# A change to a kernel

A Trainium2 kernel in raw Bass. Each change is traced through the code before it is run; then its result is given, and at the end why.

## The inputs

From the reference program:

~~~python
D_MODEL = 1024
BATCH = 1
SEQ = 512
DEPTH = 1
DEC_BATCH = 8
DEC_SEQ = 8
PAST_LEN = 4096
PAGE_SIZE = 128
D_MIX = D_MODEL
D_A = D_MIX // 2
D_B = D_MIX - D_A
GROUP_DIM = 64
N_GROUPS_A = D_A // GROUP_DIM
N_GROUPS_B = D_B // GROUP_DIM
CONV_A = 3
CONV_B = 31
IN_COLS = 3 * D_A + 2 * D_B
N_EXPERT_GROUPS = 4
EXPERTS_PER_GROUP = 8
N_EXPERTS = N_EXPERT_GROUPS * EXPERTS_PER_GROUP
TOP_K_FINE = 2
D_EXPERT = D_MODEL // 4
RMS_EPS = 1e-6
LN_EPS = 1e-5
kernel_name = "hymba_conv_hier_moe_step"
_drawn_inputs = setup_inputs
def setup_inputs(seed: int = 0) -> dict:
    key = jax.random.key(seed)
    ks = jax.random.split(key, 24)
    f32 = jnp.float32
    nrm = lambda k, shape, s: jax.random.normal(k, shape, f32) * s
    return {
        "x_prompt": nrm(ks[0], (BATCH, SEQ, D_MODEL), 1.0),
        "x_sample": nrm(ks[1], (DEC_BATCH, DEC_SEQ, D_MODEL), 1.0),
        "state_conv_a": nrm(ks[2], (DEPTH, DEC_BATCH, CONV_A - 1, D_A), 1.0),
        "state_conv_b": nrm(ks[3], (DEPTH, DEC_BATCH, CONV_B - 1, D_B), 1.0),
        "g_mix": 1.0 + nrm(ks[4], (DEPTH, D_MODEL), 0.02),
        "w_in": nrm(ks[5], (DEPTH, D_MODEL, IN_COLS), D_MODEL ** -0.5),
        "conv_a_w": nrm(ks[6], (DEPTH, CONV_A, D_A), CONV_A ** -0.5),
        "conv_b_w": nrm(ks[7], (DEPTH, CONV_B, D_B), CONV_B ** -0.5),
        "conv_b_bias": nrm(ks[8], (DEPTH, D_B), 0.02),
        "ln_g": 1.0 + nrm(ks[9], (DEPTH, D_B), 0.02),
        "ln_b": nrm(ks[10], (DEPTH, D_B), 0.02),
        "w_out": nrm(ks[11], (DEPTH, D_MIX, D_MODEL), D_MIX ** -0.5),
        "g_ffn": 1.0 + nrm(ks[12], (DEPTH, D_MODEL), 0.02),
        "w_coarse": nrm(ks[13], (DEPTH, D_MODEL, N_EXPERT_GROUPS), D_MODEL ** -0.5),
        "b_coarse": nrm(ks[14], (DEPTH, N_EXPERT_GROUPS), 0.01),
        "w_fine": nrm(ks[15], (DEPTH, N_EXPERT_GROUPS, D_MODEL, EXPERTS_PER_GROUP), D_MODEL ** -0.5),
        "b_fine": nrm(ks[16], (DEPTH, N_EXPERT_GROUPS, EXPERTS_PER_GROUP), 0.01),
        "w_gate": nrm(ks[17], (DEPTH, N_EXPERTS, D_MODEL, D_EXPERT), D_MODEL ** -0.5),
        "w_up": nrm(ks[18], (DEPTH, N_EXPERTS, D_MODEL, D_EXPERT), D_MODEL ** -0.5),
        "w_down": nrm(ks[19], (DEPTH, N_EXPERTS, D_EXPERT, D_MODEL), D_EXPERT ** -0.5),
        "g_final": 1.0 + nrm(ks[20], (D_MODEL,), 0.02),
    }
def setup_inputs(seed=0):
    import zlib
    import numpy as np
    out = dict(_drawn_inputs(seed))
    spreads = {}
    factors = {'conv_b_bias': 3.144,
     'ln_g': 8.981,
     'ln_b': 3.759,
     'b_coarse': 11.549,
     'b_fine': 13.663,
     'g_final': 25.722,
     'g_ffn': 3.09}
    for name, (base, spread) in spreads.items():
        noise = np.random.default_rng([zlib.crc32(name.encode()), seed]).standard_normal(out[name].shape)
        drawn = base * np.exp(spread * noise) if base else spread * noise
        out[name] = __import__('jax').numpy.asarray(drawn.astype(out[name].dtype))
    for name, factor in factors.items():
        out[name] = (out[name] * factor).astype(out[name].dtype)
    return out
~~~

## The kernel

This version passes the check below. Parts that the changes do not touch are left out, as marked.

~~~python
import concourse.bass as bass
from concourse import mybir
from contextlib import ExitStack
D = 1024
P = 128
KC = D // P
SEQ = 512
NS, SL = 8, 8
NTOK = SEQ + NS * SL
NT = (NTOK + P - 1) // P
TROWS = [min(P, NTOK - t * P) for t in range(NT)]
CUT = [slice(0, 2 * P), slice(2 * P, NTOK)]
LEN = [2 * P, NTOK - 2 * P]
DA = 512
CC = DA // P
KA, KB = 3, 31
HA, HB = KA - 1, KB - 1
UA = HA + SEQ + NS * (HA + SL)
UB = HB + SEQ + NS * (HB + SL)
SA, SB = HA + SEQ, HB + SEQ
WA, WB = HA + SL, HB + SL
NG, EG = 4, 8
NE = NG * EG
F = 256
T = 64
NSLOT = 6
WR = 2 * NG + NE
NEVER = -3.0e38
NPAIR = NE // 2
NBLK = NPAIR + NE + (2 * NTOK - NE * (T // 2 + 1)) // T
NIDX = NBLK + 4
PAD = 2048
QR = NS * HB // 2
XN_DVE = 4
RMS_EPS, LN_EPS = 1e-6, 1e-5
def build_step(nc, a, out):
    fp32, bf16, fp16 = mybir.dt.float32, mybir.dt.bfloat16, mybir.dt.float16
    i32, u32 = mybir.dt.int32, mybir.dt.uint32
    ALU = mybir.AluOpType
    ACT = mybir.ActivationFunctionType
    AX = mybir.AxisListType
    y_prompt, y_sample, na_p, nb_p, na_s, nb_s = out
    ctx = ExitStack()
    with ctx:
        def sb(name, shape, dt=fp32):
            return ctx.enter_context(nc.sbuf_tensor(name, shape, dt))
        def sem(name):
            return ctx.enter_context(nc.semaphore(name))
        h2_dram = nc.dram_tensor("h2_rows", (NTOK, D), fp32, kind="Internal").ap()
        y_dram = nc.dram_tensor("y_rows", (2 * NTOK, D), fp32, kind="Internal").ap()
        y_half = y_dram.rearrange("r (h d) -> (r h) d", h=2)
        PART = KC * F
        RX = sb("region_x", [P, NT * D])
        RH = sb("region_h", [P, NT * D])
        RW = sb("region_w", [P, 5 * KC * DA])
# ... lines 56 to 60 left out
        hT = RH[:, 0:KC * NTOK].rearrange("p (k n) -> p k n", k=KC)
        x1 = RH[:, :].rearrange("p (t d) -> p t d", t=NT)
        SEC = KC * DA
        sec = {n: RW[:, i * SEC:(i + 1) * SEC].rearrange("p (k n) -> p k n", k=KC)
               for i, n in enumerate(["vb", "gb", "c", "va", "b"])}
        w_out_sb = RW[:, 0:2 * SEC].rearrange("p (k n) -> p k n", k=KC)
        places = [(SLOT0, 0, SLOT0, 2 * PART),
# ... lines 68 to 86 left out
        gffn = ub_t[:, 0:D]
        gfin = ub_t[:, 0:D]
        stage = [RX[0:T, 0:D], RX[T:P, 0:D]]
        xT = z_t[:, 2 * PART:2 * PART + KC * T].rearrange("p (k n) -> p k n", k=KC)
        yblk = [ua_t[:, 3 * P + b * D // 2:3 * P + (b + 1) * D // 2] for b in range(2)]
        sg_m = ua_t[:, 0:P]
        hid = ua_t[:, P:2 * P]
        hidT = ua_t[:, 2 * P:3 * P]
        yg = [[(SLOT0 if k == 0 else RW)[:, t * D:(t + 1) * D] for t in range(NT)] for k in range(2)]
        ident = sb("ident", [P, P])
        lnmean = sb("lnmean", [P, P])
        before = sb("before", [P, P], bf16)
        onesb = sb("onesb", [P, P], bf16)
        pst = sb("pst", [P, DA])
        prow = pst[0:KB + KA + 3, :]
        grow = sb("grow", [2 * KC, P])
        par = sb("par", [P, CC * (KB + KA + 3)])
        gains = sb("gains", [P, 2 * KC])
        gmix, gffn_k = gains[:, 0:KC], gains[:, KC:2 * KC]
        sa_rows = sb("sa_rows", [NS * HA, DA])
        sb_rows = sb("sb_rows", [P, 2 * DA])
        st_b = sb_rows
        xrow = sb_rows[0:T, :]
        st_p = pst
        hist_b = sb("hist_b", [P, CC * NS * HB])[:, :].rearrange("p (c n) -> p c n", c=CC)
        hist_a = sb("hist_a", [P, CC * NS * HA])[:, :].rearrange("p (c n) -> p c n", c=CC)
        wr = sb("wr", [P, KC * WR])
        rbias = sb("rbias", [P, WR])
        small = sb("small", [P, 64])
        lg = sb("lg", [P, NT * WR])
        RTW = 900
        rt = sb("rt", [P, RTW])
        rti = sb("rti", [P, 160], i32)
        rtu = sb("rtu", [P, 32 + 8 * NT], u32)
        maskb = sb("maskb", [P, NT * NE], bf16)
        gidx = sb("gidx", [T, NIDX], u32)
        sidx = sb("sidx", [P, NIDX], u32)
        gcol = sb("gcol", [T, 2], u32)
        scol = sb("scol", [P, 2], u32)
        bound = sb("bound", [1, NE + 4], i32)
        PAIRS, ODD, LASTP = NE + 1, NE + 2, NE + 3
        eps_rms, eps_ln = small[:, 60:61], small[:, 61:62]
        carry = sb("carry", [P, 4])[:, :]
        NCON = 22 + 2 * CC
        NP = KB + KA + 3
        parv = par[:, :].rearrange("p (c n) -> p c n", c=CC)
        def wB(c, j):
            return parv[:, c, j:j + 1]
        def wA(c, j):
            return parv[:, c, KB + j:KB + j + 1]
        ps = [ctx.enter_context(nc.psum_tensor(f"bank{i}", [P, 512], fp32)) for i in range(8)]
# ... lines 138 to 150 left out
        s_sq1 = sem("s_sq1")
        s_rms1, s_rms2, s_rms3, s_lnsd = sem("s_rms1"), sem("s_rms2"), sem("s_rms3"), sem("s_lnsd")
        s_xn = sem("s_xn")
        s_xT = sem("s_xT")
# ... lines 155 to 200 left out
        s_gi = sem("s_gi")
        s_si = sem("s_si")
        s_stage = sem("s_stage")
        s_gath = [sem(f"s_gath{b}") for b in range(2)]
        s_xt_ps = sem("s_xt_ps")
        s_xt = sem("s_xt")
        s_gu = sem("s_gu")
        s_silu = sem("s_silu")
        s_hid = sem("s_hid")
        s_hT_ps = sem("s_hT_ps")
        s_hidT = sem("s_hidT")
        s_down = sem("s_down")
        s_yc = sem("s_yc")
        s_ysc = [sem(f"s_ysc{b}") for b in range(2)]
        s_mv = sem("s_mv")
        s_wexp = [[sem(f"s_wexp{i}_{n}") for n in ("gate", "up", "down")] for i in range(NSLOT)]
        s_yg = [[sem(f"s_yg{k}_{t}") for t in range(NT)] for k in range(2)]
        s_sq3 = sem("s_sq3")
        s_fin1, s_fin = sem("s_fin1"), sem("s_fin")
        s_rstd3, s_scaled = sem("s_rstd3"), sem("s_scaled")
        s_norm = [sem(f"s_norm{t}") for t in range(NT)]
        s_out = sem("s_out")
        at = [0]
        def col(n):
            at[0] += n
            return rt[:, at[0] - n:at[0]]
        iota32, iotaq, rplace = col(NE), col(NBLK), col(P)
        iota16, groupof = col(NPAIR), col(NE)
        row_f = col(2 * NT)
        halfp = col(1)
        pgr, ngm, w12 = col(NT), col(NT), col(2 * NT)
        sbase = col(NE)
        pfx = [col(16 + NE), col(16 + NE)]
        pick2 = col(4 * NE)
        v8 = col(8 * NT)
        e4, barred, masked, dlt = col(NG * NT), col(NE), col(NE), col(NT)
        mark = col(2)
        low32, sgn, sgnq, lower = col(2 * NT), col(2 * NT), col(2 * NT), col(2 * NT)
# ... lines 239 to 242 left out
        def coli(n):
            ati[0] += n
            return rti[:, ati[0] - n:ati[0]]
# ... lines 246 to 254 left out
        def two(v, t):
            return v[:, 2 * t:2 * t + 2]
        def ranks(t):
            bank = 6 + min(t, NT - 1) % 2
            return ps[bank][:, 64 + t * NE:64 + (t + 1) * NE]
        def place_rows(engine, t):
            for i in (2 * t, 2 * t + 1):
                ins = engine.tensor_scalar(ohr[:, i, :], rplace, rplf[:, i:i + 1], row_f[:, i:i + 1],
                                           ALU.is_equal, ALU.mult)
            return ins
        lgv = lg[:, :].rearrange("p (t n) -> p t n", t=NT)
        wrv = wr[:, :].rearrange("p (k n) -> p k n", k=KC)
        def sample(ap, start, width, lo, n):
            return ap[:, start:start + NS * width].rearrange("p (s w) -> p s w", s=NS)[:, :, lo:lo + n]
        block = ctx.enter_context(nc.Block())
        @block.sync
        def _(sp):
            xp, xs = a["x_prompt"][0], a["x_sample"].rearrange("s l d -> (s l) d")
            def rows_of(t):
                return xp[t * P:(t + 1) * P, :] if t < NT - 1 else xs[:, :]
            def load_x(t):
                sp.dma_start(x_in[0:TROWS[t], t, :], rows_of(t)).then_inc(s_x[t], 16)
            cols = {"b": 0, "c": 1, "va": 2, "vb": 3, "gb": 4}
            w_in = a["w_in"][0].rearrange("(k p) n -> p k n", p=P)
            def load_vb(lo, hi, done):
                sp.dma_start(sec["vb"][:, lo:hi, :], w_in[:, lo:hi, cols["vb"] * DA:(cols["vb"] + 1) * DA]).then_inc(done, 16)
            for t in range(2):
                load_x(t)
# ... lines 283 to 302 left out
            def load_part(i, part, e):
                dst = slot_dn[i] if part == 2 else slot_gu[i][:, part * PART:(part + 1) * PART]
                sp.dma_start(dst, parts[part][:, bass.ds(e, 1), :].rearrange("p e n -> p (e n)"))\
                  .then_inc(s_wexp[i][part], 16)
            def load_expert(i, e):
                for part in range(3):
                    load_part(i, part, e)
# ... lines 310 to 321 left out
            for t in range(NT):
                sp.dma_start(x1[0:TROWS[t], t, :], rows_of(t)).then_inc(s_xr, 16)
            sp.wait_ge(s_cb, 1)
            load_part(0, 2, 0)
# ... lines 326 to 343 left out
            def reload(it, i):
                last = sp.value_load(bound[0:1, bass.ds(it * NSLOT + (i + 1 - NSLOT), 1)],
                                     min_val=1, max_val=NBLK)
                for part in range(3):
                    if part == 0:
                        sp.wait_ge(s_gu, last)
                    if part == 2:
                        sp.wait_ge(s_down, last)
                    load_part(i, part, it * NSLOT + i)
# ... lines 353 to 358 left out
            odd = sp.value_load(bound[0:1, ODD:ODD + 1], min_val=0, max_val=1)
            sp.wait_ge(s_ysc[1], pairs * 16)
            sp.wait_ge(s_ysc[0], (pairs + odd) * 16)
            for t in range(NT):
                for k in range(2):
                    sp.dma_start(yg[k][t][0:TROWS[t], :], y_dram[k * NTOK + t * P:k * NTOK + t * P + TROWS[t], :])\
                      .then_inc(s_yg[k][t], 16)
            for t in range(NT):
                dst = y_prompt[0, t * P:(t + 1) * P, :] if t < NT - 1 else y_sample.rearrange("s l d -> (s l) d")
                sp.wait_ge(s_norm[t], 1)
                sp.dma_start(dst, x1[0:TROWS[t], t, :]).then_inc(s_out, 16)
            sp.wait_ge(s_hout, 16 * 5)
            sp.wait_ge(s_out, 16 * NT)
        @block.scalar
        def _(act):
            def rms(at, n, t, squared, done):
                act.wait_ge(squared, t + 1)
                nc.scalar.activation(small[0:n, at + 24 + t:at + 25 + t], small[0:n, at + t:at + t + 1], ACT.Sqrt,
                                     scale=1.0 / D, bias=eps_rms[0:n, :]).then_inc(done, 1)
            for i, name in enumerate(("g_mix", "g_ffn")):
                act.dma_start(grow[i * KC:(i + 1) * KC, :], a[name][0].rearrange("(k p) -> k p", p=P)).then_inc(s_gmix, 16)
# ... lines 380 to 382 left out
            for t in range(NT):
# ... lines 384 to 387 left out
                nc.scalar.activation(sqj[0:n, :], x_in[0:n, t, :], ACT.Square,
                                     accum_out=small[0:n, t:t + 1]).then_inc(s_sq1, 1)
                rms(0, n, t, s_sq1, s_rms1)
            for t in range(XN_DVE, NT):
# ... lines 392 to 396 left out
            def evac(i, bank, dst, func):
                act.wait_ge(s_chunk, i + 1)
                for j in range(2):
                    ins = nc.scalar.activation(dst[:, CUT[j]], ps[2 * bank + j][:, 0:LEN[j]], func)
                ins.then_inc(s_evac, 1)
# ... lines 402 to 419 left out
            for c in range(CC):
# ... lines 421 to 424 left out
                if c == 1:
                    act.wait_ge(s_hist, 3)
                    nc.scalar.activation(st_p[0:HB, :], ps[6][0:HB, :], ACT.Copy)
                    nc.scalar.activation(st_b[0:QR, 0:DA], ps[7][0:QR, :], ACT.Copy).then_inc(s_histc, 1)
                if c == 3:
                    act.wait_ge(s_var, 1)
                    for j in range(2):
                        nc.scalar.activation(rs[:, CUT[j]], ps[6 + j][:, 0:LEN[j]], ACT.Sqrt, bias=eps_ln).then_inc(s_lnsd, 1)
                if c:
                    act.wait_ge(s_za, c)
                evac(2 * CC + 3 * c + 2, 2, st[4], ACT.Copy)
                if c == 1:
                    act.wait_ge(s_hist, 4)
                    nc.scalar.activation(st_b[0:QR, DA:2 * DA], ps[6][0:QR, :], ACT.Copy).then_inc(s_histc, 1)
                if c == 2:
                    for k in range(CC):
                        act.wait_ge(s_dev, k + 1)
                        nc.scalar.activation(sq[:, k, :], z[:, CC + k, :], ACT.Square).then_inc(s_sqb, 1)
            for j in range(2):
                for k in range(CC):
                    act.wait_ge(s_zn, j * CC + k + 1)
                    nc.scalar.activation(z[:, CC + k, CUT[j]], z[:, CC + k, CUT[j]], ACT.Silu,
                                         scale=parv[:, k, KB + KA + 1:KB + KA + 2],
                                         bias=parv[:, k, KB + KA + 2:KB + KA + 3]).then_inc(s_zb, 1)
            act.wait_ge(s_var, 1)
            act.dma_start(gffn, a["g_ffn"].to_broadcast([P, D])).then_inc(s_gf, 16)
            for t in range(NT):
                n = TROWS[t]
                act.wait_ge(s_x1, 2 * t + 2)
                if t >= 2:
                    act.wait_ge(s_h2d[t % 2], 16 * (t // 2))
                nc.scalar.activation(h2[0:n, t % 2, :], x1[0:n, t, :], ACT.Square,
                                     accum_out=small[0:n, 8 + t:9 + t]).then_inc(s_sq2, 1)
                rms(8, n, t, s_sq2, s_rms2)
                if t:
                    act.wait_ge(s_lg, t)
                for j in range(2):
                    act.wait_ge(s_x1t, 2 * t + j + 1)
                    nc.scalar.activation(x1T[:, 4 * j:4 * j + 4, 0:n],
                                         ps[4 + j][:, 0:4 * n].rearrange("p (k n) -> p k n", k=4), ACT.Copy)\
                      .then_inc(s_x1T, 1)
                act.wait_ge(s_h2, t + 1)
                act.dma_start(h2_dram[t * P:t * P + n, :], h2[0:n, t % 2, :]).then_inc(s_h2d[t % 2], 16)
            act.wait_ge(s_histc, 4)
            act.dma_start(gfin, a["g_final"].rearrange("(l d) -> l d", l=1).to_broadcast([P, D])).then_inc(s_gfin, 16)
            act.dma_start(nb_p[0, 0], st_p[0:HB, :]).then_inc(s_hout, 16)
            act.dma_start(na_s[0].rearrange("s j c -> (s j) c"), st_p[32:32 + NS * HA, :]).then_inc(s_hout, 16)
# ... lines 472 to 478 left out
            act.wait_ge(s_tab, 1)
            pairs = act.value_load(bound[0:1, PAIRS:PAIRS + 1], min_val=NPAIR // 2, max_val=NBLK // 2)
            odd = act.value_load(bound[0:1, ODD:ODD + 1], min_val=0, max_val=1)
            def tokens_out(n):
                act.wait_ge(s_xt_ps, n)
                nc.scalar.activation(xT[:, :, :].rearrange("p k n -> p (k n)"), ps[0][:, :], ACT.Copy).then_inc(s_xt, 1)
            def block_of(q, b):
                act.wait_ge(s_gu, q * 2 + (b + 1))
                nc.scalar.activation(sg_m, ps[1][:, 0:P], ACT.Silu).then_inc(s_silu, 1)
                tokens_out(q * 2 + (b + 2))
                act.wait_ge(s_down, q * 2 + (b + 1))
                if not isinstance(q, int):
                    act.wait_ge(s_ysc[b], q * 16)
                nc.scalar.activation(yblk[b], ps[3][:, :], ACT.Copy).then_inc(s_yc, 1)
            tokens_out(1)
            for b in range(2):
                block_of(0, b)
            with act.Fori(1, pairs) as q:
                for b in range(2):
                    block_of(q, b)
            with act.If(odd > 0):
                block_of(pairs, 0)
            nc.scalar.activation(small[:, 62:63], eps_rms, ACT.Sqrt)
            for t in range(NT):
                n = TROWS[t]
                act.wait_ge(s_fin, t + 1)
                nc.scalar.activation(yg[0][t][0:n, :], x1[0:n, t, :], ACT.Square,
                                     accum_out=small[0:n, 16 + t:17 + t]).then_inc(s_sq3, 1)
                rms(16, n, t, s_sq3, s_rms3)
                if t < NT - 1:
                    act.wait_ge(s_rstd3, t + 1)
                    nc.scalar.activation(x1[0:n, t, :], x1[0:n, t, :], ACT.Copy,
                                         scale=small[0:n, 40 + t:41 + t]).then_inc(s_scaled, 1)
        @block.gpsimd
        def _(pool):
            pool.memset(eps_rms, RMS_EPS).then_inc(s_eps, 1)
            pool.memset(ident[:, :], 0.0).then_inc(s_const0, 1)
            pool.memset(before[:, :], 1.0).then_inc(s_const0, 1)
            pool.memset(lnmean[:, :], 1.0 / DA).then_inc(s_const, 1)
            pool.memset(onesb[:, :], 1.0).then_inc(s_const, 1)
            for c in range(CC):
                pool.memset(ub[:, c, 0:HB], 0.0).then_inc(s_const, 1)
                pool.memset(ua[:, c, 0:HA], 0.0).then_inc(s_const, 1)
            pool.memset(lg[:, :], 0.0).then_inc(s_const, 1)
            pool.memset(rbias[:, NG:2 * NG], NEVER).then_inc(s_const, 1)
            pool.memset(wrv[:, :, NG:2 * NG], 0.0).then_inc(s_const, 1)
            pool.memset(carry, 0.0).then_inc(s_const, 1)
            pool.memset(nbi[:, 0:16], 0).then_inc(s_const, 1)
            for v in pfx:
                pool.memset(v[:, 0:16], 0.0).then_inc(s_const, 1)
            pool.memset(bound[0:1, 0:1], 0).then_inc(s_const, 1)
            pool.memset(gidx[:, NBLK:NIDX], PAD).then_inc(s_const, 1)
            pool.memset(eps_ln, LN_EPS).then_inc(s_const, 1)
            H = T // 4
            halves = rplace.rearrange("p (k h a b) -> p k h a b", k=2, h=2, a=H)
            rows_lower, rows_upper = halves[:, :, 0, :, :], halves[:, :, 1, :, :]
            for v, pat, base, mul in ((iota32, [[1, NE]], 0, 0), (iotaq, [[1, NBLK]], 1, 0),
# ... lines 536 to 540 left out
                pool.iota(v, pattern=pat, base=base, channel_multiplier=mul,
                          allow_small_or_imprecise_dtypes=True).then_inc(s_const, 1)
            pool.wait_ge(s_const0, 2)
            pool.affine_select(out=ident[:, :], in_=ident[:, :], compare_op=ALU.not_equal, fill=1.0,
                               base=0, pattern=[[-1, P]], channel_multiplier=1).then_inc(s_const, 1)
            pool.affine_select(out=before[:, :], in_=before[:, :], compare_op=ALU.is_gt, fill=0.0,
# ... lines 547 to 562 left out
            for c in range(CC):
# ... lines 564 to 572 left out
                if c:
                    pool.wait_ge(s_za, c)
                pool.tensor_scalar(tA[:, 0:n3], ua[:, c, 0:n3], wA(c, 0), None, ALU.mult).then_inc(s_pa, 1)
                pool.tensor_scalar(tB[:, 0:n3], ua[:, c, 1:1 + n3], wA(c, 1), None, ALU.mult).then_inc(s_pa, 1)
                pool.wait_ge(s_pa, base + 2)
                pool.tensor_tensor(tA[:, 0:n3], tA[:, 0:n3], tB[:, 0:n3], ALU.add).then_inc(s_pa, 1)
                pool.wait_ge(s_pa, base + 3)
                pool.tensor_scalar(tB[:, 0:n3], ua[:, c, 2:2 + n3], wA(c, 2), None, ALU.mult).then_inc(s_pa, 1)
                pool.wait_ge(s_pa, base + 4)
                pool.tensor_tensor(tA[:, 0:n3], tA[:, 0:n3], tB[:, 0:n3], ALU.add).then_inc(s_pa, 1)
# ... lines 583 to 592 left out
            pool.memset(RX[:, 0:D], 0.0).then_inc(s_stage, 1)
            pool.wait_ge(s_tab, 1)
            pool.wait_ge(s_stage, 1)
            for i in range(2):
                pool.wait_ge(s_h2d[i], 16 * ((NT + 1 - i) // 2))
            def fetch(b, rows):
                pool.indirect_dma_start(stage[b], None, h2_dram[:, :],
                                        bass.IndirectOffsetOnAxis(ap=rows, axis=0),
                                        bounds_check=NTOK - 1, oob_is_err=False).then_inc(s_gath[b], 16)
            for b in range(2):
                fetch(b, gidx[:, b:b + 1])
            pairs = pool.value_load(bound[0:1, PAIRS:PAIRS + 1], min_val=NPAIR // 2, max_val=NBLK // 2)
            odd = pool.value_load(bound[0:1, ODD:ODD + 1], min_val=0, max_val=1)
            def gather(g, b):
                pool.tensor_copy(gcol[:, b:b + 1], gidx[:, bass.ds(g, 1)]).then_inc(s_gi, 1)
                pool.wait_ge(s_gi, g - 1)
                pool.tensor_tensor(carry[:, 0:1], carry[:, 1:2], carry[:, 1:2], ALU.add)
                fetch(b, gcol[:, b:b + 1])
            def scatter(g, b):
                pool.wait_ge(s_yc, g + 2)
                pool.tensor_copy(scol[:, b:b + 1], sidx[:, bass.ds(g, 1)]).then_inc(s_si, 1)
                pool.wait_ge(s_si, g + 1)
                pool.tensor_tensor(carry[:, 2:3], carry[:, 1:2], carry[:, 1:2], ALU.add)
                pool.indirect_dma_start(y_half, bass.IndirectOffsetOnAxis(ap=scol[:, b:b + 1], axis=0),
                                        yblk[b], None,
                                        bounds_check=4 * NTOK - 1, oob_is_err=False).then_inc(s_ysc[b], 16)
            for g in range(2, 4):
                pool.wait_ge(s_mv, g - 1)
                gather(g, g % 2)
            with pool.Fori(0, pairs) as h:
                for b in range(2):
                    pool.wait_ge(s_mv, h * 2 + (b + 3))
                    gather(h * 2 + (b + 4), b)
                    scatter(h * 2 + b, b)
            with pool.If(odd > 0):
                scatter(pairs * 2, 0)
            for t in range(NT - 1):
                pool.wait_ge(s_scaled, t + 1)
                pool.tensor_tensor(x1[:, t, :], x1[:, t, :], gfin, ALU.mult).then_inc(s_norm[t], 1)
        @block.vector
        def _(dve):
            done = [0]
            def link(ins):
                done[0] += 1
                ins.then_inc(s_dve, 1)
                dve.wait_ge(s_dve, done[0])
            dve.wait_ge(s_const, NCON)
            nc.vector.tensor_copy(row_f, rowi)
            link(nc.vector.tensor_scalar(nblki, parti, T.bit_length() - 1, None, ALU.arith_shift_right))
            link(nc.vector.tensor_copy(halfp, nblki))
            def rstd(at, n, t):
                c = small[0:n, at + 24 + t:at + 25 + t]
                link(nc.vector.reciprocal(c, c))
            def gain_in(t):
                n = TROWS[t]
                dve.wait_ge(s_xT, t + 1)
                for j in range(2):
                    ins = nc.vector.tensor_tensor(hT[:, 4 * j:4 * j + 4, t * P:t * P + n],
                                                  ps[4 + 2 * (t % 2) + j][:, 0:4 * n].rearrange("p (k n) -> p k n", k=4),
                                                  gmix[:, 4 * j:4 * j + 4].unsqueeze(2).to_broadcast([P, 4, n]), ALU.mult)
                ins.then_inc(s_hT, 1)
            def norm_in(t):
                n = TROWS[t]
                dve.wait_ge(s_rms1, t + 1)
                if t >= XN_DVE:
                    c = small[0:n, 24 + t:25 + t]
                    nc.vector.reciprocal(c, c).then_inc(s_rstd1, 1)
                    return
                rstd(0, n, t)
                if t >= 2:
                    dve.wait_ge(s_xT, t - 1)
                nc.vector.tensor_scalar(xn[0:n, t % 2, :], x_in[0:n, t, :], small[0:n, 24 + t:25 + t], None,
                                        ALU.mult).then_inc(s_xn, 1)
            norm_in(0)
# ... lines 667 to 679 left out
            def conv(ins):
                done_conv[0] += 1
                ins.then_inc(s_conv, 1)
                return done_conv[0]
# ... lines 684 to 713 left out
            def add_chunks(v, ready):
                for k in (0, 2):
                    ready(k + 2)
                    ins = nc.vector.tensor_tensor(sq[:, k, :], v(k), v(k + 1), ALU.add)
                link(ins)
                return nc.vector.tensor_tensor(sq[:, 0, :], sq[:, 0, :], sq[:, 2, :], ALU.add)
            add_chunks(lambda k: z[:, CC + k, :], lambda k: None).then_inc(s_cb, 1)
            dve.wait_ge(s_mu, 1)
            for k in range(CC):
# ... lines 723 to 735 left out
            def logits(t):
                n = TROWS[t]
                dve.wait_ge(s_lg, t + 1)
                nc.vector.scalar_tensor_tensor(out=lgv[0:n, t, :], in0=ps[6 + t % 2][0:n, 0:WR], scalar=small[0:n, 32 + t:33 + t],
                                               in1=rbias[0:n, :], op0=ALU.mult, op1=ALU.add).then_inc(s_lgc, 1)
# ... lines 741 to 764 left out
            def some(v, t, k):
                return v[:, 2 * t:2 * (t + k)]
            def rank_sum(t, at=0):
                return nc.vector.tensor_tensor(pick2[:, at * 2 * NE:(at + 1) * 2 * NE].rearrange("p (k e) -> p k e", k=2),
                                               ohe[:, 2 * t:2 * t + 2, :],
                                               ranks(t).unsqueeze(1).to_broadcast([P, 2, NE]), ALU.mult)
            def rank_of(t, k=1):
                return nc.vector.tensor_reduce(some(rankf, t, k),
                                               pick2[:, 0:2 * k * NE].rearrange("p (k e) -> p k e", e=NE), AX.X, ALU.add)
            def split(t, k=1):
                nc.vector.tensor_scalar(some(qrel, t, k), some(ranki, t, k), T.bit_length() - 1, None, ALU.arith_shift_right)
                return nc.vector.tensor_scalar(some(rpl, t, k), some(ranki, t, k), T - 1, None, ALU.bitwise_and)
            def shifted(t, k=1):
                return nc.vector.tensor_scalar(some(ranki, t, k), some(rankf, t, k), float(T // 2), None, ALU.add)
            def halve(t, k=1):
                nc.vector.tensor_tensor(some(sgnq, t, k), some(qrel, t, k), some(sgn, t, k), ALU.mult)
                return nc.vector.scalar_tensor_tensor(out=some(lower, t, k), in0=some(qrel, t, k), scalar=0.0,
                                                      in1=some(low32, t, k), op0=ALU.is_equal, op1=ALU.mult)
            def placed(t, k=1):
                return nc.vector.tensor_tensor(some(rplf, t, k), some(rpl, t, k), some(lower, t, k), ALU.subtract)
            def place(t):
                dve.wait_ge(s_rank, t + 1)
                rank_sum(t).then_inc(s_ranked, 1)
                dve.wait_ge(s_ranked, t + 1)
                link(rank_of(t))
                link(shifted(t))
                link(split(t))
                link(halve(t))
                placed(t).then_inc(s_place, 1)
# ... lines 794 to 849 left out
            for t in (NT - 2, NT - 1):
                place_rows(nc.vector, t).then_inc(s_placel, 1)
            nc.vector.tensor_scalar(bound[0:1, PAIRS:PAIRS + 1], nblki[0:1, :], 1, None, ALU.arith_shift_right)
            nc.vector.tensor_scalar(bound[0:1, ODD:ODD + 1], nblki[0:1, :], 1, None, ALU.bitwise_and)
            link(nc.vector.tensor_scalar(pairi[0:1, :], nblki[0:1, :], 1, None, ALU.arith_shift_right))
            nc.vector.tensor_scalar(bound[0:1, LASTP:LASTP + 1], pairi[0:1, :], -1, None, ALU.add)
            dve.wait_ge(s_inv, 1)
            nc.vector.tensor_scalar(vge[0:T, :], ps[0][0:T, 0:NBLK], float(PAD - NTOK), -float(NTOK), ALU.is_le, ALU.mult)
            link(nc.vector.tensor_scalar(vrow, ps[0][:, 0:NBLK], -1.0, float(PAD), ALU.mult, ALU.add))
            nc.vector.tensor_scalar(sidx[:, 0:NBLK], vrow, 2.0, halfp, ALU.mult, ALU.add)
            link(nc.vector.tensor_tensor(gidx[:, 0:NBLK], vrow[0:T, :], vge[0:T, :], ALU.add))
            nc.vector.memset(mark[:, 0:1], 1.0).then_inc(s_yc, 1)
            nc.vector.memset(mark[:, 1:2], 1.0).then_inc(s_tab, 1)
            dve.wait_ge(s_ex, 2)
            link(nc.vector.tensor_reduce(pgr, e4.rearrange("p (t g) -> p t g", g=NG), AX.X, ALU.add))
            link(nc.vector.tensor_scalar(ngm, dlt, 1.0, None, ALU.add))
            link(nc.vector.tensor_tensor(pgr, pgr, ngm, ALU.mult))
            link(nc.vector.reciprocal(w12[:, 0:NT], pgr))
            link(nc.vector.tensor_tensor(w12[:, NT:2 * NT], w12[:, 0:NT], dlt, ALU.mult))
            dve.wait_ge(s_tab, 1)
            pairs = dve.value_load(bound[0:1, PAIRS:PAIRS + 1], min_val=NPAIR // 2, max_val=NBLK // 2)
            odd = dve.value_load(bound[0:1, ODD:ODD + 1], min_val=0, max_val=1)
            def move(q, b):
                dve.wait_ge(s_gath[b], q * 16 + 16)
                if not isinstance(q, int) or b:
                    dve.wait_ge(s_xt_ps, q * 2 + b)
                nc.vector.tensor_copy(xrow.rearrange("r (k p) -> r k p", k=KC),
                                      stage[b].rearrange("r (p k) -> r k p", k=KC)).then_inc(s_mv, 1)
            def block_of(q, b):
                dve.wait_ge(s_silu, q * 2 + (b + 1))
                nc.vector.tensor_tensor(hid, sg_m, ps[1][:, P:2 * P], ALU.mult).then_inc(s_hid, 1)
                dve.wait_ge(s_hT_ps, q * 2 + (b + 1))
                nc.vector.tensor_copy(hidT, ps[2][:, 0:P]).then_inc(s_hidT, 1)
                move(q + 1, b)
            dve.wait_ge(s_hout, 16 * 5)
            move(0, 0)
            move(0, 1)
            with nc.vector.Fori(0, pairs) as q:
                for b in range(2):
                    block_of(q, b)
            with nc.vector.If(odd > 0):
                block_of(pairs, 0)
            dve.wait_ge(s_gfin, 16)
            def rstd_out(t):
                c = small[0:TROWS[t], 40 + t:41 + t]
                dve.wait_ge(s_rms3, t + 1)
                nc.vector.reciprocal(c, c).then_inc(s_rstd3, 1)
            for t in range(NT):
                n = TROWS[t]
                xt = x1[0:n, t, :]
                for k in range(2):
                    dve.wait_ge(s_yg[k][t], 16)
                    ins = nc.vector.scalar_tensor_tensor(out=xt, in0=yg[k][t][0:n, :],
                                                         scalar=w12[0:n, k * NT + t:k * NT + t + 1],
                                                         in1=xt, op0=ALU.mult, op1=ALU.add)
                    if k == 0:
                        ins.then_inc(s_fin1, 1)
                        if t:
                            rstd_out(t - 1)
                        dve.wait_ge(s_fin1, t + 1)
                ins.then_inc(s_fin, 1)
            rstd_out(NT - 1)
            dve.wait_ge(s_rstd3, NT)
            nc.vector.scalar_tensor_tensor(out=xt, in0=xt, scalar=small[0:n, 40 + t:41 + t], in1=gfin[0:n, :],
                                           op0=ALU.mult, op1=ALU.mult).then_inc(s_norm[t], 1)
        @block.tensor
        def _(pe):
            mm = nc.tensor.matmul
            tr = nc.tensor.transpose
            pe.wait_ge(s_const, NCON)
            def keep_busy(n, bank=5):
                for _ in range(n):
                    mm(ps[bank][:, :], onesb[:, :], ident[:, :].bitcast(bf16)[:, 0:2 * P].unsqueeze(1)
                       .to_broadcast([P, 2, 2 * P]), start=True, stop=True)
            keep_busy(8, 3)
            pe.wait_ge(s_gmix, 32)
            tr(ps[0][:, 0:2 * KC], grow[:, :], ident[0:2 * KC, 0:2 * KC]).then_inc(s_gT, 1)
            def params():
                pe.wait_ge(s_par, 16 * 8)
                for c in range(CC):
                    for i in range(2):
                        at = (c % 2) * NS * HB + i * QR
                        tr(ps[2 + c // 2][:, at:at + QR], sb_rows[0:QR, i * DA + c * P:i * DA + (c + 1) * P], ident[0:QR, 0:QR])
                pe.wait_ge(s_hT, NT - 1)
                for c in range(CC):
                    cs = slice(c * P, (c + 1) * P)
                    tr(ps[6][:, c * NP:(c + 1) * NP], prow[:, cs], ident[0:NP, 0:NP])
                    ins = tr(ps[6][:, 256 + c * NS * HA:256 + (c + 1) * NS * HA], sa_rows[:, cs], ident[0:NS * HA, 0:NS * HA])
                ins.then_inc(s_pT, 1)
            def x_transpose(t):
                n = TROWS[t]
                pe.wait_ge(s_xn, t + 1)
                if t >= 2:
                    pe.wait_ge(s_hT, t - 1)
                for k in range(KC):
                    ins = tr(ps[4 + 2 * (t % 2) + k // 4][:, (k % 4) * n:(k % 4 + 1) * n], xn[0:n, t % 2, k * P:(k + 1) * P],
                             ident[0:n, 0:n])
                ins.then_inc(s_xT, 1)
            def half_chunk(name, c, bank, j, ks):
                for k in ks:
                    ins = mm(ps[2 * bank + j][:, 0:LEN[j]], sec[name][:, k, c * P:(c + 1) * P],
                             hT[:, k, CUT[j]], start=(k == 0), stop=(k == KC - 1))
                return ins
            def chunk(name, c, bank):
                for k in range(KC):
                    for j in range(2):
                        ins = mm(ps[2 * bank + j][:, 0:LEN[j]], sec[name][:, k, c * P:(c + 1) * P],
                                 hT[:, k, CUT[j]], start=(k == 0), stop=(k == KC - 1))
                ins.then_inc(s_chunk, 1)
# ... lines 959 to 978 left out
            def rows_out(bank, n, src):
                for c in range(CC):
                    ins = tr(ps[bank][0:n, c * P:(c + 1) * P], src(c), ident[:, :])
                ins.then_inc(s_hist, 1)
# ... lines 983 to 1029 left out
            def x1_transpose(t):
                n = TROWS[t]
                if t == 0:
                    pe.wait_ge(s_evac, 5 * CC)
                for j in range(2):
                    pe.wait_ge(s_x1, 2 * t + j + 1)
                    if t:
                        pe.wait_ge(s_x1T, 2 * t + j - 1)
                    for k in range(4 * j, 4 * j + 4):
                        ins = tr(ps[4 + j][:, (k % 4) * n:(k % 4 + 1) * n], x1[0:n, t, k * P:(k + 1) * P], ident[0:n, 0:n])
                    ins.then_inc(s_x1t, 1)
            def logits(t):
                n = TROWS[t]
                if t >= 2:
                    pe.wait_ge(s_lgc, t - 1)
                    pe.wait_ge(s_ranked, t - 1)
                else:
                    pe.wait_ge(s_histc, 4)
                for k in range(KC):
                    if k % 4 == 0:
                        pe.wait_ge(s_x1T, 2 * t + k // 4 + 1)
                    ins = mm(ps[6 + t % 2][0:n, 0:WR], x1T[:, k, 0:n], wrv[:, k, :], start=(k == 0), stop=(k == KC - 1))
                ins.then_inc(s_lg, 1)
            def rank(t):
                pe.wait_ge(s_mask, t + 1)
                for v in ((t, NT) if t == NT - 1 else (t,)):
                    for u in range(t + 1):
                        n = TROWS[u]
                        ins = mm(ranks(v), (before if u == v else onesb)[0:n, :],
                                 maskb[0:n, u * NE:(u + 1) * NE], start=(u == 0), stop=(u == t))
                ins.then_inc(s_rank, 1)
# ... lines 1061 to 1104 left out
            H = T // 2
            def tokens(k0, k1):
                for k in range(k0, k1):
                    ins = tr(ps[0][:, k * T:(k + 1) * T], xrow[:, k * P:(k + 1) * P], ident[0:T, 0:T])
                return ins
            def block_of(g, halves, turn):
                pe.wait_ge(s_xt, g + 1)
                for k in range(KC):
                    for h in range(2):
                        if halves[0] == halves[1]:
                            ins = mm(ps[1][h * T:(h + 1) * T, 0:2 * P].rearrange("p (w f) -> p w f", w=2), xT[:, k, :],
                                     wgu[halves[0]][:, :, k, h, :], start=(k == 0), stop=(k == KC - 1))
                            continue
                        for half, i in enumerate(halves):
                            r0 = h * T + half * H
                            ins = mm(ps[1][r0:r0 + H, 0:2 * P].rearrange("p (w f) -> p w f", w=2),
                                     xT[:, k, half * H:(half + 1) * H],
                                     wgu[i][:, :, k, h, :], start=(k == 0), stop=(k == KC - 1))
                ins.then_inc(s_gu, 1)
                pe.wait_ge(s_mv, g + 2)
                mm(ps[5][0:32, 0:1], onesb[:, 0:32], onesb[:, 0:1], start=True, stop=True)
                tokens(0, KC // 2)
                pe.wait_ge(s_hid, g + 1)
                tr(ps[2][:, 0:P], hid, ident[:, :]).then_inc(s_hT_ps, 1)
                tokens(KC // 2, KC).then_inc(s_xt_ps, 1)
                pe.wait_ge(s_hidT, g + 1)
                pe.wait_ge(s_yc, g + 1)
                for i in sorted(set(halves)):
                    pe.wait_ge(s_wexp[i][2], turn * 16 + 16)
                for c in range(F // P):
                    for quarter in range(4):
                        r0, h = quarter % 2 * H, quarter // 2
                        ins = mm(ps[3][quarter * H:(quarter + 1) * H, :], hidT[:, c * T + r0:c * T + r0 + H],
                                 wdn[halves[quarter % 2]][:, c, h * 512:(h + 1) * 512],
                                 start=(c == 0), stop=(c == F // P - 1))
                ins.then_inc(s_down, 1)
            keep_busy(18)
            pe.wait_ge(s_tab, 1)
            pe.wait_ge(s_mv, 1)
            tokens(0, KC).then_inc(s_xt_ps, 1)
            def pair(it, i):
                e = it * NSLOT + i
                first = pe.value_load(bound[0:1, bass.ds(e, 1)], min_val=0, max_val=NBLK - 1)
                after = pe.value_load(bound[0:1, bass.ds(e + 1, 1)], min_val=1, max_val=NBLK)
                end = pe.value_load(bound[0:1, bass.ds(e + 2, 1)], min_val=1, max_val=NBLK)
                for part in range(2):
                    pe.wait_ge(s_wexp[i][part], it * 16 + 16)
                with pe.If(after > first + 1):
                    with pe.Fori(first, after - 1) as g:
                        block_of(g, (i, i), it)
                for part in range(2):
                    pe.wait_ge(s_wexp[i + 1][part], it * 16 + 16)
                block_of(after - 1, (i, i + 1), it)
                with pe.If(end > after):
                    with pe.Fori(after, end) as g:
                        block_of(g, (i + 1, i + 1), it)
            with pe.Fori(0, NE // NSLOT) as it:
                for i in range(0, NSLOT, 2):
                    pair(it, i)
            for i in range(0, NE % NSLOT, 2):
                pair(NE // NSLOT, i)
_INS = ["x_prompt", "x_sample", "state_conv_a", "state_conv_b", "g_mix", "w_in", "conv_a_w", "conv_b_w",
        "conv_b_bias", "ln_g", "ln_b", "w_out", "g_ffn", "w_coarse", "b_coarse", "w_fine", "b_fine",
        "w_gate", "w_up", "w_down", "g_final"]
_OUTS = [(1, SEQ, D), (NS, SL, D), (1, 1, HA, DA), (1, 1, HB, DA), (1, NS, HA, DA), (1, NS, HB, DA)]
def kernel(**inputs):
    import numpy as _np
    import concourse.bacc as _bacc
    from concourse import mybir as _mybir
    from concourse.bass_utils import run_bass_kernel_spmd as _run
    nc = _bacc.Bacc("TRN2", target_bir_lowering=False, num_devices=1)
    arrays, args, outs = {}, {}, []
    for name in _INS:
        v = _np.ascontiguousarray(inputs[name])
        arrays[f"in_{name}"] = v
        args[name] = nc.dram_tensor(f"in_{name}", v.shape, _mybir.dt.from_np(v.dtype), kind="ExternalInput").ap()
    for i, shape in enumerate(_OUTS):
        outs.append(nc.dram_tensor(f"out_{i}", shape, _mybir.dt.float32, kind="ExternalOutput").ap())
    build_step(nc, args, outs)
    r = _run(nc, [arrays], core_ids=[0])
    return tuple(r.results[0][f"out_{i}"] for i in range(len(_OUTS)))
~~~

## The check

Each version is built for the chip and then run in the instruction-level simulator with its race detector on. The run must end, and the outputs must be finite and agree with the reference within bounds. A version can fail by a data race, a semaphore race, a deadlock, NaN or inf, wrong values, a read of memory that it has not written, or a refusal by the build. The simulator fills memory that was never written with NaN and refuses most reads of bytes that still belong to an earlier tile.

## Change 1, to the kernel above

~~~diff
--- before.py
+++ after.py
@@ -32,6 +32,7 @@
 PAD = 2048
 QR = NS * HB // 2
 XN_DVE = 4
+BY_PE = (1, 3)
 RMS_EPS, LN_EPS = 1e-6, 1e-5
 def build_step(nc, a, out):
     fp32, bf16, fp16 = mybir.dt.float32, mybir.dt.bfloat16, mybir.dt.float16
@@ -108,6 +109,7 @@
         st_b = sb_rows
         xrow = sb_rows[0:T, :]
         st_p = pst
+        diag = [[pst[:, (2 * i + k) * P:(2 * i + k + 1) * P] for k in range(2)] for i in range(len(BY_PE))]
         hist_b = sb("hist_b", [P, CC * NS * HB])[:, :].rearrange("p (c n) -> p c n", c=CC)
         hist_a = sb("hist_a", [P, CC * NS * HA])[:, :].rearrange("p (c n) -> p c n", c=CC)
         wr = sb("wr", [P, KC * WR])
@@ -217,7 +219,8 @@
         s_yg = [[sem(f"s_yg{k}_{t}") for t in range(NT)] for k in range(2)]
         s_sq3 = sem("s_sq3")
         s_fin1, s_fin = sem("s_fin1"), sem("s_fin")
-        s_rstd3, s_scaled = sem("s_rstd3"), sem("s_scaled")
+        s_rstd3, s_diag, s_comb = sem("s_rstd3"), sem("s_diag"), sem("s_comb")
+        s_sqhalf, s_eps3 = sem("s_sqhalf"), sem("s_eps3")
         s_norm = [sem(f"s_norm{t}") for t in range(NT)]
         s_out = sem("s_out")
         at = [0]
@@ -501,14 +504,22 @@
             nc.scalar.activation(small[:, 62:63], eps_rms, ACT.Sqrt)
             for t in range(NT):
                 n = TROWS[t]
-                act.wait_ge(s_fin, t + 1)
+                if t in BY_PE:
+                    i = BY_PE.index(t)
+                    act.wait_ge(s_comb, i + 1)
+                    nc.scalar.activation(yg[0][t][:, 512:D], ps[5 + 2 * i][:, :], ACT.Square,
+                                         accum_out=small[:, 8 + t:9 + t]).then_inc(s_sqhalf, 1)
+                    nc.scalar.activation(yg[0][t][:, 0:512], ps[4 + 2 * i][:, :], ACT.Square,
+                                         accum_out=small[:, 16 + t:17 + t]).then_inc(s_sq3, 1)
+                    act.wait_ge(s_sq3, t + 1)
+                    act.wait_ge(s_eps3, i + 1)
+                    nc.scalar.activation(small[:, 40 + t:41 + t], small[:, 16 + t:17 + t], ACT.Sqrt,
+                                         scale=1.0 / D, bias=small[:, 48 + t:49 + t]).then_inc(s_rms3, 1)
+                    continue
+                act.wait_ge(s_fin, t - sum(p < t for p in BY_PE) + 1)
                 nc.scalar.activation(yg[0][t][0:n, :], x1[0:n, t, :], ACT.Square,
                                      accum_out=small[0:n, 16 + t:17 + t]).then_inc(s_sq3, 1)
                 rms(16, n, t, s_sq3, s_rms3)
-                if t < NT - 1:
-                    act.wait_ge(s_rstd3, t + 1)
-                    nc.scalar.activation(x1[0:n, t, :], x1[0:n, t, :], ACT.Copy,
-                                         scale=small[0:n, 40 + t:41 + t]).then_inc(s_scaled, 1)
         @block.gpsimd
         def _(pool):
             pool.memset(eps_rms, RMS_EPS).then_inc(s_eps, 1)
@@ -608,27 +619,31 @@
                 pool.wait_ge(s_gi, g - 1)
                 pool.tensor_tensor(carry[:, 0:1], carry[:, 1:2], carry[:, 1:2], ALU.add)
                 fetch(b, gcol[:, b:b + 1])
-            def scatter(g, b):
-                pool.wait_ge(s_yc, g + 2)
+            def scatter(g, b, count):
+                pool.wait_ge(s_yc, count)
                 pool.tensor_copy(scol[:, b:b + 1], sidx[:, bass.ds(g, 1)]).then_inc(s_si, 1)
-                pool.wait_ge(s_si, g + 1)
+                pool.wait_ge(s_si, count)
                 pool.tensor_tensor(carry[:, 2:3], carry[:, 1:2], carry[:, 1:2], ALU.add)
                 pool.indirect_dma_start(y_half, bass.IndirectOffsetOnAxis(ap=scol[:, b:b + 1], axis=0),
                                         yblk[b], None,
                                         bounds_check=4 * NTOK - 1, oob_is_err=False).then_inc(s_ysc[b], 16)
+            pool.memset(scol[:, :], 0).then_inc(s_si, 1)
             for g in range(2, 4):
                 pool.wait_ge(s_mv, g - 1)
                 gather(g, g % 2)
-            with pool.Fori(0, pairs) as h:
+            with pool.Fori(0, pairs - 1) as h:
                 for b in range(2):
                     pool.wait_ge(s_mv, h * 2 + (b + 3))
                     gather(h * 2 + (b + 4), b)
-                    scatter(h * 2 + b, b)
+                    scatter(h * 2 + b, b, h * 2 + (b + 2))
+            for b in range(2):
+                scatter(pairs * 2 + (b - 2), b, pairs * 2 + b)
             with pool.If(odd > 0):
-                scatter(pairs * 2, 0)
-            for t in range(NT - 1):
-                pool.wait_ge(s_scaled, t + 1)
-                pool.tensor_tensor(x1[:, t, :], x1[:, t, :], gfin, ALU.mult).then_inc(s_norm[t], 1)
+                scatter(pairs * 2, 0, pairs * 2 + 2)
+            for i, t in enumerate(BY_PE):
+                pool.wait_ge(s_sqhalf, i + 1)
+                pool.tensor_scalar(small[:, 48 + t:49 + t], small[:, 8 + t:9 + t], 1.0 / D, RMS_EPS, ALU.mult, ALU.add)\
+                    .then_inc(s_eps3, 1)
         @block.vector
         def _(dve):
             done = [0]
@@ -880,38 +895,53 @@
                 nc.vector.tensor_tensor(hid, sg_m, ps[1][:, P:2 * P], ALU.mult).then_inc(s_hid, 1)
                 dve.wait_ge(s_hT_ps, q * 2 + (b + 1))
                 nc.vector.tensor_copy(hidT, ps[2][:, 0:P]).then_inc(s_hidT, 1)
-                move(q + 1, b)
             dve.wait_ge(s_hout, 16 * 5)
+            for i, t in enumerate(BY_PE):
+                for k in range(2):
+                    nc.vector.tensor_scalar(diag[i][k], ident[:, :], w12[:, k * NT + t:k * NT + t + 1], None,
+                                            ALU.mult).then_inc(s_diag, 1)
             move(0, 0)
             move(0, 1)
             with nc.vector.Fori(0, pairs) as q:
                 for b in range(2):
                     block_of(q, b)
+                    move(q + 1, b)
             with nc.vector.If(odd > 0):
                 block_of(pairs, 0)
             dve.wait_ge(s_gfin, 16)
-            def rstd_out(t):
-                c = small[0:TROWS[t], 40 + t:41 + t]
+            def add_rows(t, done):
+                n = TROWS[t]
+                for k in range(2):
+                    dve.wait_ge(s_yg[k][t], 16)
+                    if k:
+                        dve.wait_ge(s_fin1, done)
+                    nc.vector.scalar_tensor_tensor(out=x1[0:n, t, :], in0=yg[k][t][0:n, :],
+                                                   scalar=w12[0:n, k * NT + t:k * NT + t + 1],
+                                                   in1=x1[0:n, t, :], op0=ALU.mult, op1=ALU.add)\
+                        .then_inc(s_fin if k else s_fin1, 1)
+            def normed(t):
+                n = TROWS[t]
+                c = small[0:n, 40 + t:41 + t]
                 dve.wait_ge(s_rms3, t + 1)
                 nc.vector.reciprocal(c, c).then_inc(s_rstd3, 1)
-            for t in range(NT):
-                n = TROWS[t]
-                xt = x1[0:n, t, :]
-                for k in range(2):
-                    dve.wait_ge(s_yg[k][t], 16)
-                    ins = nc.vector.scalar_tensor_tensor(out=xt, in0=yg[k][t][0:n, :],
-                                                         scalar=w12[0:n, k * NT + t:k * NT + t + 1],
-                                                         in1=xt, op0=ALU.mult, op1=ALU.add)
-                    if k == 0:
-                        ins.then_inc(s_fin1, 1)
-                        if t:
-                            rstd_out(t - 1)
-                        dve.wait_ge(s_fin1, t + 1)
-                ins.then_inc(s_fin, 1)
-            rstd_out(NT - 1)
-            dve.wait_ge(s_rstd3, NT)
-            nc.vector.scalar_tensor_tensor(out=xt, in0=xt, scalar=small[0:n, 40 + t:41 + t], in1=gfin[0:n, :],
-                                           op0=ALU.mult, op1=ALU.mult).then_inc(s_norm[t], 1)
+                dve.wait_ge(s_rstd3, t + 1)
+                if t in BY_PE:
+                    i = BY_PE.index(t)
+                    for j in range(2):
+                        ins = nc.vector.scalar_tensor_tensor(out=x1[:, t, j * 512:(j + 1) * 512], in0=ps[4 + 2 * i + j][:, :],
+                                                             scalar=c, in1=gfin[:, j * 512:(j + 1) * 512],
+                                                             op0=ALU.mult, op1=ALU.mult)
+                else:
+                    ins = nc.vector.scalar_tensor_tensor(out=x1[0:n, t, :], in0=x1[0:n, t, :], scalar=c, in1=gfin[0:n, :],
+                                                         op0=ALU.mult, op1=ALU.mult)
+                ins.then_inc(s_norm[t], 1)
+            add_rows(0, 1)
+            normed(0)
+            add_rows(2, 2)
+            normed(1)
+            add_rows(4, 3)
+            for t in (2, 3, 4):
+                normed(t)
         @block.tensor
         def _(pe):
             mm = nc.tensor.matmul
@@ -1163,6 +1193,18 @@
                     pair(it, i)
             for i in range(0, NE % NSLOT, 2):
                 pair(NE // NSLOT, i)
+            pe.wait_ge(s_diag, 2 * len(BY_PE))
+            for i, t in enumerate(BY_PE):
+                for j in range(2):
+                    mm(ps[4 + 2 * i + j][:, :], ident[:, :], x1[:, t, j * 512:(j + 1) * 512], start=True, stop=False)
+            keep_busy(18, 0)
+            for i, t in enumerate(BY_PE):
+                for k in range(2):
+                    pe.wait_ge(s_yg[k][t], 16)
+                    for j in range(2):
+                        ins = mm(ps[4 + 2 * i + j][:, :], diag[i][k], yg[k][t][:, j * 512:(j + 1) * 512],
+                                 start=False, stop=(k == 1))
+                ins.then_inc(s_comb, 1)
 _INS = ["x_prompt", "x_sample", "state_conv_a", "state_conv_b", "g_mix", "w_in", "conv_a_w", "conv_b_w",
         "conv_b_bias", "ln_g", "ln_b", "w_out", "g_ffn", "w_coarse", "b_coarse", "w_fine", "b_fine",
         "w_gate", "w_up", "w_down", "g_final"]
~~~

### Trace

1. The diff, hunk by hunk.
 - `BY_PE = (1, 3)`.
 - `diag`: four [128,128] views of `pst`.
 - Semaphores `s_diag`, `s_comb`, `s_sqhalf`, `s_eps3` replace `s_scaled`.
 - Scalar tail: t=1,3 squared from banks 5/4 and 7/6, `small` columns 9, 11, 17, 19, 41, 43, 49, 51; waits on `s_fin` renumbered.
 - Pool: `scatter` takes a count, `scol` memset, loop to `pairs - 1`, two tail scatters, eps columns; the gain multiply is removed.
 - Vector: `move` leaves `block_of`, diag built, `add_rows`/`normed` replace the final loop.
 - Tensor: identity matmuls into banks 4–7, `keep_busy(18, 0)` into bank 0, diag matmuls.

2. `diag` storage. `pst` is 512 columns, so indices 0..3 times 128 fit exactly. Do the history stores still read `st_p`? The vector engine runs `dve.wait_ge(s_hout, 16 * 5)` before the four writes, so all five stores have landed. `w12` ends in `link`, which waits for completion. The tensor engine waits `s_diag` 4. Closed.

3. Pool gather counts. NT=5. Take pairs=8. Gathers: 0,1 by `fetch`, 2,3 unrolled, then h=0..6 gives 4..17, total 18 = 2·pairs+2, nine per buffer. Moves: two, plus two for each q=0..7, total 18; `move(q + 1, b)` at q=7 waits for `s_gath` 9·16, which is met. The tensor engine waits `s_mv` g+2; the last g is 15 (odd=0) or 16 (odd=1), needing 17 or 18. Both are supplied. `move(8, 1)` waits `s_xt_ps` 17; block 15 brings it to 17, after needing only `s_mv` 17. No cycle.

4. Scatter counts. `s_si` begins at 1 from the memset, so after the copy for block g it is g+2. Loop: h=0,b=0 count 2 for g=0; h=6,b=1 count 15 for g=13. Tail: g=14, count 16; g=15, count 17. Odd: g=16, count 18. `s_yc` begins at 1 from `mark`, so g+2 is the copy of block g. A `scol` column is reused only after the scalar engine's `s_ysc[b]` wait for the previous scatter on it. Final totals match the sync engine's `pairs * 16` and `(pairs + odd) * 16`. That removes the deadlock question.

5. Scalar and vector tail order. Scalar waits: t=0 `s_fin` 1; t=1 `s_comb` 1; t=2 `s_fin` 2; t=3 `s_comb` 2; t=4 `s_fin` 3. Vector: add 0, normed 0, add 2, normed 1, add 4, normed 2,3,4. `normed(1)` needs `s_rms3` 2, which depends on `s_comb` and not on later vector work; t=2 gets `s_fin` 2 before it. `s_fin1` thresholds 1,2,3 match the order. `s_rstd3` reaches t+1 in order. Every wait can be met.

6. The eps column. The scalar engine accumulates half the squares in `small[:, 8 + t]`; the pool waits `s_sqhalf` i+1 and writes `small[:, 48 + t]` = half/D + eps; the scalar engine waits `s_eps3` i+1 and takes it as bias of the Sqrt. The sum is the full mean square plus eps. The pool touches only SBUF here, as the Trainium skill's GPSIMD page requires. Whether left-out lines use columns 49 or 51 cannot be seen. By then it is the tail anyway.

7. Banks 4–7 in the combine. `start=True, stop=False` with the identity puts x1 there; the diag matmuls add weighted rows with `start=False`. One group per bank, so no `first_mm` clears another group's bits, in keeping with the PSUM page of the Trainium skill. Earlier readers of 4 and 5 (`x1T` copies) were awaited by the logits; readers of 6 and 7 (`ranks`) precede `s_tab`. The scalar engine reads 5 then 4 after `s_comb` 1, while the tensor engine fills 6 and 7: separate banks. Vector reads follow `s_rms3`. The overwriting of `x1[:, t]` and `yg[0][t]` also follows `s_comb`, after the tensor engine's reads.

8. New operands. `scalar_tensor_tensor` has one PSUM tensor input and one SBUF input, which is allowed. The matmul outputs are 512 fp32, one bank each. Both are legal.

9. `keep_busy(18, 0)` on bank 0. Who read bank 0 last? Scalar `tokens_out` copies `ps[0]` into `xT` after `s_xt_ps` n, then increments `s_xt`. With N blocks, the last block g=N-1 still runs `tokens(KC // 2, KC).then_inc(s_xt_ps, 1)`, bringing it to N+1, and the scalar engine in its last `block_of` runs `tokens_out(N + 1)`, reading all of `ps[0]`. Does the tensor engine wait for that read before rewriting the bank?

10. Waits on the tensor engine after that increment, with N=16, g=15:
 - `s_hidT` 16: the vector copy of `ps[2]`, which depends on `s_hT_ps`, not on the scalar copy.
 - `s_yc` 16: the initial mark plus 15 copies, so block 14's `yblk` copy. On the scalar queue that precedes block 15's Silu and `tokens_out(17)`.
 - `s_wexp`: weight loads, issued behind earlier blocks.
 - `s_diag` 4: built before the first move.
 
 Inside a block the protection is `pe.wait_ge(s_xt, g + 1)` at the top of the next block. No next block exists, and the new code has no `s_xt` wait at 17. The `s_yg` waits, which would imply the final scatter and so the scalar copy, come after `keep_busy`. With odd=1 the same holds at g=16 and `s_xt` 18.

11. Could elapsed time order it? Between lie the down matmuls and four identity matmuls, so the copy probably finishes first in time. But that is no semaphore edge, and the engines are independent. The PSUM page states that a tensor write against a scalar read of one bank and quadrant is a collision and has to be semaphore-guarded. The original `keep_busy(18)` used bank 5, which no one was reading at that point. So a scalar read and a tensor write of bank 0 are unordered on every routing.

12. Weighing. Counts, values, legality and the combine in banks 4–7 close. The remaining fault is the bank 0 write by `keep_busy(18, 0)` against the last `tokens_out` read, with no connecting wait. The junk never reaches an output, so values would stay right; the race detector is what should stop this version, as a data race. The residual doubt is whether the detector judges by ordering or by simulated overlap.

Verdict before the run: it fails with a data race (chance of passing: 22 in 100).

### Result

The version failed with a data race.

~~~text
PsumBankConflict: PSUM bank conflict (core 0): PE WRITE(bank0) and the earlier Activation READ(bank0) both use PSUM bank 0, partitions 0-31, and nothing orders them: the earlier instruction is Activation instruction #205 and engine PE is only synchronized with Activation instructions through #204.
Prior Instruction I-625 : ACT Activation wait:S[s_xt_ps]>=R[Activation_tmp_622] out=[dt.float32@z_set+4096:[[4608, 128], [1, 512]]] in=[dt.float32@bank0_set:[[512, 128], [1, 512]], 0, 1, 0] func=ActivationFunctionType.Copy  update:S[s_xt]++1
Current Instruction I-3355 :  PE Matmult out=[dt.float32@bank0_set:[[512, 128], [1, 512]]] in=[dt.bfloat16@ident_set:[[256, 128], [0, 2], [1, 256]], dt.bfloat16@onesb_set:[[128, 128], [1, 128]]] start_tensor_calc=True stop_tensor_calc=True tile_size=(128, 128) tile_position=(0, 0) 
~~~

## Trying a fix

Steps 9 and 10 found it: `PE WRITE(bank0)` is `keep_busy(18, 0)`, and Activation #205, I-625, is the last `tokens_out` copy. PE is synchronized only through #204. Bank 2 supplies the missing order: its last reader is covered by PE's `s_hidT` wait.

~~~diff
--- before.py
+++ after.py
@@ -1198,5 +1198,5 @@
                 for j in range(2):
                     mm(ps[4 + 2 * i + j][:, :], ident[:, :], x1[:, t, j * 512:(j + 1) * 512], start=True, stop=False)
-            keep_busy(18, 0)
+            keep_busy(18, 2)
             for i, t in enumerate(BY_PE):
                 for k in range(2):
~~~

The last block waits `s_hidT` g+1 before its down matmuls, so the vector read of `ps[2]` is ordered before the new writes, and nothing reads bank 2 afterwards. The open groups in banks 4 to 7 keep their bits. No semaphore count changes. The main risk is a fault hidden behind the first one in the combine or tail, such as a left-out use of `small` columns 49 or 51. Chance of passing: 83 in 100.

The patched version passed the check.

The pass confirms that moving the filler to bank 2 removes the reported conflict, and no hidden fault in the combine, the tail or the `small` columns stopped the simulated run; the patched version was not run on a chip. It cures the fault: `s_hidT` already orders the last read of `ps[2]`, so no wait is added. The matmul count is unchanged, and no part of the change is given up.

## Why change 1 failed

The PSUM page of the Trainium skill gives the rule: a scalar read and a tensor write of one bank and quadrant need an ordering. Inside the loops `pe.wait_ge(s_xt, g + 1)` supplies it. Before the change the tensor engine wrote nothing to `ps[0]` after the last block, so the final copy needed no guard.

On a chip an overlap would raise `PSUM_COLLISION`. Whether the two overlap in time is not run.

The trace in hindsight. Step 10 decided it, after step 9 asked the right question.

The counts of steps 3 and 4 hold at eight pairs: 18 gathers, 18 moves, and scatter counts 16, 17 and, where `odd` is 1, 18 at the end.

Step 11's remark that the copy "probably finishes first in time" is a guess and not run. Step 6 left the `small` columns open because of left-out lines. The residual doubt of step 12 is settled: the checker reports missing ordering. The patched version changes only the bank, so the combine and the scatter counts stand in it and pass.

To carry over. When filler matmuls are added after a loop, find the last read or write by each other engine of the chosen PSUM bank in the quadrants that the matmuls write, and check that a wait on the tensor queue covers it, since a guard at the top of the next iteration does not protect the final one.
